# A change to a kernel

A Trainium2 kernel in Tile. Each change is traced through the code before it is run; then its result is given, and at the end why.

## The inputs

From the reference program:

~~~python
D_MODEL = 2048
BATCH = 1
SEQ = 512
DEPTH = 1
CHUNK = 64
N_META = 16
D_RWKV = 1024
RWKV_HEAD = 64
N_RWKV_HEADS = D_RWKV // RWKV_HEAD
D_DECAY_LORA = 64
D_AAA_LORA = 64
D_CONV = 1024
CONV_GROUP = 64
CONV_WIDTH = 3
RMS_EPS = 1e-6
LNX_EPS = 64e-5
RW_COLS = 4 * D_RWKV + D_DECAY_LORA + D_AAA_LORA
CV_COLS = 4 * D_CONV
IN_COLS = RW_COLS + CV_COLS
D_MIX = D_RWKV + D_CONV
kernel_name = "hymba_rwkv7_shortconv_block"
_drawn_inputs = setup_inputs
def setup_inputs(seed: int = 0) -> dict:
    key = jax.random.key(seed)
    ks = jax.random.split(key, 20)
    f32 = jnp.float32
    x = jax.random.normal(ks[0], (BATCH, SEQ, D_MODEL), f32)
    meta_tokens = jax.random.normal(ks[1], (N_META, D_MODEL), f32)
    norm_in_g = 1.0 + 0.05 * jax.random.normal(ks[2], (DEPTH, D_MODEL), f32)
    w_in = jax.random.normal(ks[3], (DEPTH, D_MODEL, IN_COLS), f32) * D_MODEL ** -0.5
    mu_shift = jax.random.uniform(ks[4], (DEPTH, RW_COLS), f32)
    w0 = jax.random.uniform(ks[5], (DEPTH, D_RWKV), f32, minval=-6.0, maxval=1.0)
    w_lora_up = jax.random.normal(ks[6], (DEPTH, D_DECAY_LORA, D_RWKV), f32) * D_DECAY_LORA ** -0.5
    a0 = 0.1 * jax.random.normal(ks[7], (DEPTH, D_RWKV), f32)
    a_lora_up = jax.random.normal(ks[8], (DEPTH, D_AAA_LORA, D_RWKV), f32) * D_AAA_LORA ** -0.5
    k_k = 0.85 + 0.05 * jax.random.normal(ks[9], (DEPTH, D_RWKV), f32)
    k_a = 1.0 + 0.05 * jax.random.normal(ks[10], (DEPTH, D_RWKV), f32)
    r_k = 0.1 * jax.random.normal(ks[11], (DEPTH, N_RWKV_HEADS, RWKV_HEAD), f32)
    lnx_g = 1.0 + 0.05 * jax.random.normal(ks[12], (DEPTH, D_RWKV), f32)
    lnx_b = 0.01 * jax.random.normal(ks[13], (DEPTH, D_RWKV), f32)
    conv_w = jax.random.normal(ks[14], (DEPTH, CONV_WIDTH, D_CONV), f32) * CONV_WIDTH ** -0.5
    w_out = jax.random.normal(ks[15], (DEPTH, D_MIX, D_MODEL), f32) * D_MIX ** -0.5
    norm_f_g = 1.0 + 0.05 * jax.random.normal(ks[16], (D_MODEL,), f32)
    return {"x": x, "meta_tokens": meta_tokens, "norm_in_g": norm_in_g, "w_in": w_in,
            "mu_shift": mu_shift, "w0": w0, "w_lora_up": w_lora_up, "a0": a0,
            "a_lora_up": a_lora_up, "k_k": k_k, "k_a": k_a, "r_k": r_k,
            "lnx_g": lnx_g, "lnx_b": lnx_b, "conv_w": conv_w, "w_out": w_out,
            "norm_f_g": norm_f_g}
def setup_inputs(seed=0):
    import zlib
    import numpy as np
    out = dict(_drawn_inputs(seed))
    spreads = {}
    factors = {'w_lora_up': 3.754,
     'a0': 5.063,
     'k_k': 12.272,
     'k_a': 3.761,
     'lnx_g': 3.981,
     'lnx_b': 28.445}
    for name, (base, spread) in spreads.items():
        noise = np.random.default_rng([zlib.crc32(name.encode()), seed]).standard_normal(out[name].shape)
        drawn = base * np.exp(spread * noise) if base else spread * noise
        out[name] = __import__('jax').numpy.asarray(drawn.astype(out[name].dtype))
    for name, factor in factors.items():
        out[name] = (out[name] * factor).astype(out[name].dtype)
    return out
~~~

## The kernel

This version passes the check below. Parts that the changes do not touch are left out, as marked.

~~~python
from contextlib import ExitStack, nullcontext
import numpy as np
import concourse.bass as bass
import concourse.tile as tile
from concourse import mybir
from concourse._compat import with_exitstack
F32 = mybir.dt.float32
F32R = mybir.dt.float32r
I32 = mybir.dt.int32
AF = mybir.ActivationFunctionType
ALU = mybir.AluOpType
AX = mybir.AxisListType
PSUM = bass.MemoryType.PSUM
DRAM = bass.MemoryType.DRAM
P = 128
DM = 2048
KT = DM // P
SEQ = 512
META = 16
L = SEQ + META
CH = 64
NCH = SEQ // CH + 1
LP = NCH * CH
NPAIR = 8
ALPHA = -0.3032653298563167
RMS_EPS = 1e-6
LNX_EPS = 64e-5
C_ID, C_GM, C_BM, C_ON = 0, 128, 384, 512
C_N = 513
V_NG, V_MU, V_W0, V_A0, V_KK, V_KA, V_LG, V_LB, V_RK, V_CW = 0, 16, 49, 57, 65, 73, 81, 89, 97, 105
V_N = 129
BLK = CH * 16 + 16
OPW = 6 * CH
O_A, O_B, O_R, O_X = (0, 128), (64, 192), 256, 320
SCR = NCH * 8 * BLK + 64
FW = dict(
# ... lines 37 to 39 left out
AHEAD, WEIGHTS = 6000, 3000
# ... lines 41 to 61 left out
LX = 576
OUT_SHIFT = 40
def shift_of(what, i, part):
    if what == "out":
        return OUT_SHIFT
    if what in ("B", "gc"):
        return 16
    return 32
@with_exitstack
def hymba_kernel(ctx: ExitStack, tc: tile.TileContext, xt, xtok, front, w_in, w_out, pv, lup, cst, msk, gf, out):
    nc = tc.nc
    ctx.enter_context(tc.manual_schedule(engines={mybir.EngineType.PE}))
    cp = ctx.enter_context(tc.tile_pool(name="cp", bufs=1))
    dp = ctx.enter_context(tc.tile_pool(name="dp", bufs=2, space=DRAM))
    wp = ctx.enter_context(tc.tile_pool(name="wp", bufs=3))
    pvt = cp.tile([P, V_N], F32, name="pvt")
    cs = cp.tile([P, C_N], F32, name="cs")
    mhalf = cp.tile([P, 8], F32, name="mhalf")
# ... lines 80 to 82 left out
    opd = [dp.tile([NCH * P * OPW], F32, tag=f"opd{j}", name=f"opd{j}", bufs=1) for j in range(NPAIR)]
    rbd = [dp.tile([P, SEQ], F32, tag=f"rbd{j}", name=f"rbd{j}", bufs=1) for j in range(NPAIR)]
    gated = [dp.tile([P, SEQ], F32, tag=f"gated{j}", name=f"gated{j}", bufs=1) for j in range(NPAIR)]
    vd = dp.tile([NCH * P * NPAIR * CH], F32, tag="vd", name="vd", bufs=1)
    bd = dp.tile([(NCH - 1) * P * NPAIR * P], F32, tag="bd", name="bd", bufs=1)
    yd = dp.tile([2 * NPAIR * CH, SEQ], F32, tag="yd", name="yd", bufs=1)
    mixd = {j: dp.tile([P, SEQ], F32, tag=f"mixd{j}", name=f"mixd{j}", bufs=1) for j in range(NPAIR, KT)}
    def col(off, i=0):
        return pvt[:, off + i : off + i + 1]
    def rsqrt(y, v):
        nc.gpsimd.tensor_tensor(out=y, in0=v, in1=mhalf[:, 0 : v.shape[1]], op=ALU.pow)
# ... lines 94 to 105 left out
    N_IN = len(stream)
# ... lines 107 to 109 left out
    def parts_of(kind, name):
        t = wp.tile([P, 2 * 512 + 64], F32R, tag="hl", name=name, bufs=6)
        o = shift_of(*kind)
        return t[:, o : o + 512], t[:, o + 512 : o + 1024]
    def kind_of(j):
        if j >= N_IN:
            return "out", 0, 0
        return plan[j % 4] + (j // 4 * 2,) if j < 8 else plan[j // 2] + (j % 2 * 2,)
    def split_w(q, rq, eng):
        what, i, half = kind_of(q // 2)
        hi, lo = parts_of((what, i, half + q % 2), f"w{q}")
        nc.scalar.copy(hi, rq)
        low[q] = eng.tensor_tensor(out=lo, in0=rq, in1=hi.bitcast(F32), op=ALU.subtract).ins
        quarters[q] = (hi, lo)
    def prefetch(upto):
        while state["next"] < min(upto, len(stream) if chain else N_IN):
            j = state["next"]
            raw = chain[j - N_IN] if j >= N_IN else wp.tile([P, 1024], F32, tag="raw", name=f"wr{j}", bufs=3)
            state["dma"] = nc.sync.dma_start(raw, stream[j]).ins
            with tc.high_priority(offset=WEIGHTS):
                for q in range(2):
                    split_w(2 * j + q, raw[:, q * 512 : (q + 1) * 512], nc.vector)
            state["next"] = j + 1
    keep = ctx.enter_context(tc.tile_pool(name="keep", bufs=1, side="right"))
    ph2 = ExitStack()
    cq = ph2.enter_context(tc.tile_pool(name="cq", bufs=1, side="right", reuse_waits="tile"))
    ph1 = ExitStack()
    xp = ph1.enter_context(tc.tile_pool(name="xp", bufs=1))
    xh = xp.tile([P, KT, LX], F32R, name="xh")
    xl = xp.tile([P, KT, LX], F32R, name="xl")
    rs = xp.tile([P, L], F32, name="rs")
    rst = xp.tile([P, 4], F32, name="rst")
    rsx = cq.tile([P, 2 * META], F32, name="rsx")
    la = cq.tile([P, 2, L], F32R, name="la")
    omm = xp.tile([P, 33], F32, name="omm")
    hv = xp.tile([P, 6, 8], F32, name="hv")
    hl = cp.tile([P, 2, 8], F32, name="hl")
    smask = cq.tile([P, NCH, CH], F32, name="smask")
    pm = ph1.enter_context(tc.tile_pool(name="pm", bufs=4, space=PSUM))
    pz = ph1.enter_context(tc.tile_pool(name="pz", bufs=2, space=PSUM))
    pi = ph1.enter_context(tc.tile_pool(name="pi", bufs=1, space=PSUM))
    scr_x = [dp.tile([SCR], F32, tag=f"sx{b}", name=f"sx{b}", bufs=1) for b in range(2)]
    tp = ph1.enter_context(tc.tile_pool(name="tp", bufs=1))
    def tr(name, dt=F32):
        return cq.tile([P, LP], dt, tag="tr", name=name, bufs=5)
    def tm(name):
        return tp.tile([P, LP], F32, tag="tm", name=name, bufs=3)
    warm = tp.tile([P, 1], F32, name="warm")
    nc.gpsimd.memset(warm, 0.0)
    cold = tp.tile([P, P], F32, tag="tm", name="cold", bufs=3)
    nc.vector.memset(cold, 0.0)
    pwarm = pi.tile([P, 512], F32, tag="ser", name="pwarm")
    for n in range(8):
        nc.tensor.matmul(pwarm[:, n % 4 * P : n % 4 * P + P], cold, cold, start=True, stop=True)
    accd = cq.tile([P, L], F32, tag="k", name="accd")
    raw = {}
    def view(tag, n):
        dims = {
            "v": [P, LP], "vs": [P, NCH, CH], "ar": [P, NCH, 2, CH], "bk": [P, NCH, 3, CH], "g": [P, SEQ],
            "r0": [P, SEQ], "xT0": [P, NCH, CH], "xT1": [P, NCH, CH], "e1": [P, NCH, CH + 1], "bt": [P, 2, NCH - 1, CH],
        }.get(tag, [P, 2, NCH, P])
        t = cq.tile(dims, F32, tag=tag, name=f"in_{tag}", bufs=2 if tag[0:2] == "xT" else 1)
        return bass.AP(tensor=t.tensor, offset=t.offset, ap=[list(t.ap[0]), [1, n]])
    def load_x(tag, a, n):
        t = view(tag, n * L)
        nc.sync.dma_start(t.rearrange("p (k l) -> p k l", k=n), xt[:, a : a + n, :])
        for k in range(n):
            raw[a + k] = t[:, k * L : (k + 1) * L]
    def split_x(kt, cols=slice(0, L)):
        gain = ng[:, kt : kt + 1]
        nc.scalar.activation(xh[:, kt, cols], raw[kt][:, cols], AF.Copy, scale=gain)
        return nc.vector.scalar_tensor_tensor(
            out=xl[:, kt, cols], in0=raw[kt][:, cols], scalar=gain, in1=xh[:, kt, cols].bitcast(F32),
            op0=ALU.mult, op1=ALU.subtract,
        ).ins
    def square_x(kt, first=False):
        sq = accd if first else tr(f"sqx{kt}")[:, 0:L]
        nc.scalar.activation(sq, raw[kt], AF.Square)
        if not first:
            nc.vector.tensor_tensor(out=accd, in0=accd, in1=sq, op=ALU.add)
    def load_w(n, tag):
        t = view(tag, 512)
        nc.sync.dma_start(t, stream[n][:, 512:1024])
        return t
    def split_piece(n, a, t):
        hi, lo = quarters[2 * n]
        cols = slice(a, a + t.shape[1])
        nc.scalar.copy(hi[:, cols], t)
        nc.vector.tensor_tensor(out=lo[:, cols], in0=t, in1=hi[:, cols].bitcast(F32), op=ALU.subtract)
# ... lines 199 to 278 left out
    FULL = ((0, 272), (272, L))
    TAIL = ((14, 272), (272, L))
    REAL = ((META, L),)
    HALF, EX = META + SEQ // 2, 2 * META
    WIDE = {"full": (L + EX, L, L + META + 2), "tail": (L + 4, L, L + 2)}
    def copy_meta():
        for o, x, a, b in ((0, xh, META - 2, META), (2, xl, META - 2, META), (4, xh, 0, META - 2), (META + 2, xl, 0, META - 2)):
            nc.scalar.copy(xh[:, :, L + o : L + o + b - a], x[:, :, a:b].bitcast(F32))
    def copy_scale():
        for o, a, b in ((0, META - 2, META), (2, META - 2, META), (4, 0, META - 2), (META + 2, 0, META - 2)):
            nc.scalar.copy(rsx[:, o : o + b - a], rs[:, a:b])
        nc.scalar.copy(rst, rsx[:, 0:4])
# ... lines 291 to 317 left out
    def banks(ranges, name, pool, tag):
        return [pool.tile([P, b - a], F32, tag=tag, name=f"ps_{name}_{r}") for r, (a, b) in enumerate(ranges)]
    def next_banks():
        what, i = plan[state["tile"] + 1]
        return [pm.tile([P, 512], F32, tag="main", name=f"ps_{what}{i}_{r}") for r in range(2)]
# ... lines 323 to 337 left out
    def scaled(ranges, ps, dst, base):
        if len(ranges) == 2 and ps[0].shape[1] == SEQ // 2:
            n = ps[1].shape[1] - SEQ // 2
            e = (tp if n == 4 else cq).tile([P, n], F32, tag=f"ex{n}", name="ex", bufs=2)
# ... lines 342 to 356 left out
    def shift_full(ps, m, name, dst):
        pr = tp.tile([P, L + 1], F32, tag="pr", name=f"pr_{name}", bufs=2)
        nc.gpsimd.memset(pr[:, 0:1], 0.0)
        scaled(FULL, ps, pr, -1)
        sh = tm(f"sh_{name}")[:, 0:L]
        nc.scalar.activation(sh, pr[:, 0:L], AF.Copy, scale=col(V_MU, m))
        for (a, b), d in dst:
            nc.vector.scalar_tensor_tensor(
                out=d, in0=pr[:, a + 1 : b + 1], scalar=omm[:, m : m + 1], in1=sh[:, a:b], op0=ALU.mult, op1=ALU.add
            )
    def shift_real(ps, m, name, dst):
        pr = tp.tile([P, L + 1], F32, tag="pr", name=f"pr_{name}", bufs=2)
        scaled(TAIL, ps, pr, 14)
        sh = tm(f"sh_{name}")[:, 0:SEQ]
        nc.scalar.activation(sh, pr[:, 1 : SEQ + 1], AF.Copy, scale=col(V_MU, m))
        nc.vector.scalar_tensor_tensor(
            out=dst, in0=pr[:, 2 : SEQ + 2], scalar=omm[:, m : m + 1], in1=sh, op0=ALU.mult, op1=ALU.add
        )
    def padded(t):
        return (((0, META), t[:, 0:META]), ((META, L), t[:, CH:LP]))
    def gate(g, name):
        th = tm(f"th_{name}")[:, 0:SEQ]
        nc.scalar.activation(th, g, AF.Tanh, scale=0.5)
        nc.vector.scalar_tensor_tensor(out=g, in0=th, scalar=1.0, in1=g, op0=ALU.add, op1=ALU.mult)
    def use_lora(ps):
        pre = tm("lora_pre")[:, 0:L]
        shift_full(ps, 32, "lora", (((0, L), pre),))
        th = tr("lora_th")[0:64, 0:L]
        al = tr("lora_al")[0:64, 0:L]
        nc.scalar.activation(th, pre[0:64], AF.Tanh)
        nc.vector.tensor_copy(al, pre[64:128])
        for j, t in enumerate((th, al)):
            nc.scalar.copy(la[0:64, j], t)
            nc.vector.tensor_tensor(out=la[64:128, j], in0=t, in1=la[0:64, j].bitcast(F32), op=ALU.subtract)
    got = {}
    def behind_of(what):
        return tc.issue_after(state.pop(what)) if what in state else nullcontext()
    def use(what, i, ps):
        if what == "lora":
            use_lora(ps)
        elif what in ("k", "v"):
            t = cq.tile([P, LP], F32, tag=what, name=f"{what}{i}")
# ... lines 399 to 401 left out
        elif what in ("r", "g"):
            t = cq.tile([P, SEQ], F32, tag=f"r{i % 2}" if what == "r" else "g", name=f"{what}{i}")
            shift_real(ps, tile_of[what] + i, f"{what}{i}", t)
            if what == "g":
                gate(t, f"r{i}")
                later(20000 if i % 2 else 8000, lambda: nc.sync.dma_start(gated[i], t))
            got[what, i] = t
        elif what == "C":
# ... lines 410 to 412 left out
        elif what == "h":
# ... lines 414 to 418 left out
            cv = tp.tile([P, SEQ], F32, tag="cw", name=f"cv{i}")
# ... lines 420 to 428 left out
        elif what == "B":
            b = tm(f"b{i}")[:, 0:SEQ] if i else tp.tile([P, SEQ], F32, tag="bg", name="b0")
            scaled(REAL, ps, b, META)
            got[what, i] = b
            if i:
                nc.gpsimd.tensor_tensor(out=got["h", i], in0=got["h", i], in1=b, op=ALU.mult)
        else:
            cv = got["h", i]
            g = tm(f"gc{i}")[:, 0:SEQ] if i < NPAIR - 1 else tp.tile([P, SEQ], F32, tag="bg", name=f"gc{i}")
            with behind_of("split"):
                scaled(REAL, ps, g, META)
            gate(g, f"c{i}")
            o = direct.get(8 + i, cv)
            nc.vector.scalar_tensor_tensor(out=o, in0=cv, scalar=0.5, in1=g, op0=ALU.mult, op1=ALU.mult)
            if o is cv:
                later(9000, lambda: nc.sync.dma_start(mixd[8 + i], cv), False)
        ready.add((what, i))
    ready = set()
    direct = {}
    def token_scale_sums():
        pss = pi.tile([P, 8], F32, tag="misc", name="pss")
        for j, (a, b) in enumerate(((0, 128), (128, 256), (256, 384), (384, 512), (512, L))):
            nc.tensor.matmul(pss[0 : b - a, j : j + 1], accd[:, a:b], cs[:, C_ON : C_ON + 1], start=True, stop=True)
        var = tp.tile([P, 3, 8], F32, tag="nv", name="var0")
        nc.gpsimd.memset(var[:, 0], 1.0)
        for a, b, n in ((0, 4, P), (4, 5, META)):
            nc.vector.tensor_scalar(
                out=var[:n, 0, a:b], in0=pss[:n, a:b], scalar1=1.0 / DM, scalar2=RMS_EPS, op0=ALU.mult, op1=ALU.add
            )
        rsqrt(var[:, 1], var[:, 0])
        yb = cq.tile([P, 5, P], F32, tag="gt0", name="yb")
        nc.gpsimd.tensor_copy(yb, var[:, 1, 0:5].unsqueeze(2).to_broadcast([P, 5, P]))
        return yb
    def token_scale(yb, part):
        prs = pi.tile([P, 512], F32, tag="misc", name="prs")
        if part == 0:
            for j in range(4):
                nc.tensor.transpose(prs[:, j * P : (j + 1) * P], yb[:, j], ident)
            nc.vector.tensor_copy(rs[:, 0:512], prs)
        else:
            nc.tensor.transpose(prs[:, 0:META], yb[0:META, 4], ident[0:META, 0:META])
            nc.vector.tensor_copy(rs[:, 512:L], prs[:, 0:META])
            copy_scale()
            copy_meta()
    def mains():
# ... lines 474 to 476 left out
        pd = [pi.tile([P, SEQ], F32, tag="ser", name="ps_B0")]
        four = ((pa, FULL), (pb, FULL), (pc, TAIL), (pd, REAL))
        for k in range(4):
            for n, (ps, rg) in enumerate(four):
                if k == n == 0:
                    hi, lo = quarters[0]
                    for ww, xx, first in ((hi, xh, True), (lo, xh, False), (hi, xl, False)):
                        for p, (a, b) in zip(ps, rg):
                            nc.tensor.matmul(p, ww[:, 0:P], xx[:, 0, a:b], start=first, stop=False)
                            yield (b - a) * 0.43
                    continue
# ... lines 488 to 519 left out
    clock = [0.0]
    def later(ns, fn, waits=True):
        pending.append((clock[0] + ns, fn, waits))
        pending.sort(key=lambda e: e[0])
    def run_pending(upto):
        while pending and pending[0][0] <= upto:
            fn = pending.pop(0)[1]
            with tc.issue_after(state["dma"]):
                fn()
    def flush():
        held = [e for e in pending if not e[2]]
        pending[:] = [e for e in pending if e[2]]
        run_pending(float("inf"))
        pending[:] = held
    def step():
        t = next(flow, None)
        if t is None:
            run_pending(float("inf"))
        else:
            clock[0] += t
            run_pending(clock[0])
        return t
    def fill(ns):
        while ns > 0:
            seen = len(ready)
            t = step()
            if t is None:
                return
            ns -= t
            if len(ready) > seen:
                ns += FW["evac"]
    def until(*key):
        while key not in ready:
            step()
    def low_rank(i, j, up, w0, name, pad):
# ... lines 555 to 557 left out
        for a, b in ((0, 272), (272, L)):
            z = pz.tile([P, b - a], F32, tag="tz", name=f"{name}_{a}")
            nc.tensor.matmul(z, hi[:, j], la[:, j, a:b], start=True, stop=False)
            nc.tensor.matmul(z, lo[:, j], la[:, j, a:b], start=False, stop=True)
            with tc.high_priority(offset=AHEAD):
# ... lines 563 to 565 left out
                else:
                    nc.scalar.activation(t[:, 5 * CH : LP], z, AF.Tanh, bias=w0, scale=0.5)
            fill(FW["lora"])
        return t
    def ahead():
        return tc.high_priority(offset=AHEAD)
    def c3(t):
        return t.rearrange("p (c s) -> p c s", s=CH)
    def lora_up(i):
        raw = cq.tile([P, 2, P], F32, tag="lur", name=f"lur{i}")
        hi = cq.tile([P, 2, P], F32R, tag="luh", name=f"luh{i}")
        lo = cq.tile([P, 2, P], F32R, tag="lul", name=f"lul{i}")
        nc.sync.dma_start(raw, lup[i])
        nc.scalar.copy(hi, raw)
        nc.vector.tensor_tensor(out=lo, in0=raw, in1=hi.bitcast(F32), op=ALU.subtract)
        return hi, lo
    heads = [(h, slice(64 * h, 64 * h + 64), slice(64 - 64 * h, 128 - 64 * h)) for h in range(2)]
    place = [(i % 2) * 4 + i // 2 for i in range(NPAIR)]
    dd = keep.tile([P, NCH, NPAIR], F32, name="dd")
    def spot(i, row, rows_n, c0, cn, step, o, n):
        d = opd[i]
        return bass.AP(
            tensor=d.tensor, offset=d.offset + (c0 * P + row) * OPW + o, ap=[[OPW, rows_n], [step * P * OPW, cn], [1, n]]
        )
    def stash(i, src, o, n, row=0, rows_n=P, c0=0, cn=NCH, step=1):
        nc.sync.dma_start(spot(i, row, rows_n, c0, cn, step, o, n), src)
    def behind(dst, src):
        with tc.issue_after(state["dma"]):
            nc.sync.dma_start(dst, src)
    def stash_later(ns, *a):
        later(ns, lambda: stash(*a))
    def second_level(z):
        return [t[:, 256:512].rearrange("p (q k s) -> p q k s", q=2, s=32) for t in z]
    def prepare(i):
# ... lines 600 to 602 left out
        ar = cq.tile([P, NCH, 2, CH], F32, tag="ar", name=f"ar{i}")
        bk = cq.tile([P, NCH, 3, CH], F32, tag="bk", name=f"bk{i}")
        e1 = cq.tile([P, NCH, CH + 1], F32, tag="e1", name=f"e1{i}")
        up = lora_up(i)
        fill(FW["start"] if i else 6700)
        tz = low_rank(i, 0, up, hv[:, 0, i : i + 1], f"tz{i}", -1.0)
        ta = low_rank(i, 1, up, hv[:, 1, i : i + 1], f"ta{i}", 0.0)
# ... lines 610 to 641 left out
        nc.scalar.activation(sq, k, AF.Square, scale=col(V_KK, i))
        fill(FW["gram_b" if p else "gram"] + FW["meta"].get(i, 0))
        late = state["step"] > 48
        early = None
        if not p and "levels" in state:
            assert late
            early = next_banks()
            state["out"] = state["levels"].pop(0)(second_level(early))
        gt = cq.tile([P, 2, NCH, P], F32, tag=f"gt{p}", name=f"gt{i}")
        nc.gpsimd.memset(gt[:, :, 0, META:P], 0.0)
        def gram(z, c, c0):
            for h, hs, ho in heads:
                nc.tensor.matmul(
                    z[h][:, c - c0],
                    bk[hs, c, h : h + 2, :].rearrange("p a s -> p (a s)"),
                    ar[hs, c].rearrange("p a s -> p (a s)"),
                    start=True, stop=True,
                )
# ... lines 660 to 685 left out
        def sums_of(z):
            return head_sums(z[0][:, 96 : 96 + NS], sq, NS), head_sums(z[1][:, 96 : 96 + P], r, P)
        def head_sums(z, x, n):
            for j in range(4):
                nc.tensor.matmul(
                    z[32 * j : 32 * j + 32], cs[:, C_BM + 48 : C_BM + 80], x[:, j * n : (j + 1) * n],
                    start=True, stop=True, tile_position=(0, 32 * j),
                )
            return z
        def masked(z, c0, c1):
            with ahead():
                for h in range(2):
                    nc.vector.tensor_tensor(
                        out=gt[:, h, c0:c1],
                        in0=z[h],
                        in1=gmask[:, h].unsqueeze(1).to_broadcast([P, c1 - c0, P]),
                        op=ALU.mult,
                    )
        NS = LP // 4
# ... lines 705 to 708 left out
        za = [pz.tile([P, 4, P], F32, tag="tz", name=f"g{i}_1_{h}") for h in range(2)]
        zc = [pi.tile([P, 4, P], F32, tag=("misc", "ser")[h], name=f"g{i}_5_{h}") for h in range(2)]
# ... lines 711 to 715 left out
        masked(zc, 5, 9)
        fill(FW["gram2"] - FW["meta"].get(i, 0) + FW["misc"])
        bt = cq.tile([P, 2, NCH - 1, CH], F32, tag="bt", name=f"bt{i}")
        for a in range(2):
            nc.vector.transpose(bt[:, a], bk[:, 0 : NCH - 1, a])
        sg = dp.tile([SCR], F32, tag="sg", name=f"sg{i}")
        sn = dp.tile([2 * LP], F32, tag="sn", name=f"sn{i}")
        sx = scr_x[i % 2]
        def rows(t, h):
            slots = ((0, 0, NCH),) if h == 0 else ((NCH, 1, NCH - 1), (2 * NCH - 1, 0, 1))
            return [
                (c, n, bass.AP(tensor=t.tensor, offset=t.offset + o * 4 * BLK, ap=[[CH, CH], [4 * BLK, n], [1, CH]]))
                for o, c, n in slots
            ]
        def blocks(t):
            return bass.AP(tensor=t.tensor, offset=t.offset, ap=[[BLK, 8 * NCH], [CH, 16], [1, 16]])
# ... lines 732 to 736 left out
        NB = 8 * NCH
        d = cq.tile([NB, 256], F32, tag="d", name=f"d{i}").rearrange("p (s t) -> p s t", t=16)
        stash_later(1500, i, ar[:, :, 1], O_R, CH)
        for h, hs, ho in heads:
# ... lines 741 to 743 left out
        nd = cq.tile([NB, 16], F32, tag="nd", name=f"nd{i}")
# ... lines 745 to 747 left out
        sb = dp.tile([32 * SEQ], F32, tag="sb", name=f"sb{i}")
        copies = bass.AP(tensor=sb.tensor, offset=sb.offset, ap=[[P, 4], [SEQ, 32], [1, P]])
        spread = bass.AP(tensor=sb.tensor, offset=sb.offset, ap=[[SEQ, 32], [0, 4], [1, SEQ]])
        later(1000, lambda: nc.sync.dma_start(copies, nb))
        later(5000, lambda: nc.sync.dma_start(r, spread))
        y = cq.tile([NB, 256], F32, tag="y", name=f"y{i}").rearrange("p (s t) -> p s t", t=16)
        nc.gpsimd.memset(y, 0.0)
# ... lines 755 to 759 left out
        tt = cq.tile([NB, 64], F32, tag="tt", name=f"tt{i}")
# ... lines 761 to 763 left out
        def sub(x, r0, c0, dims):
            return bass.AP(tensor=x.tensor, offset=x.offset + r0 * 16 + c0, ap=[list(x.ap[0])] + dims)
# ... lines 766 to 786 left out
        xT = cq.tile([P, NCH, CH], F32, tag=f"xT{p}", name=f"xT{i}", bufs=2)
        xo = cq.tile([P, 4, 32], F32, tag=f"xo{p}", name=f"xo{i}", bufs=2)
        e1_, e12, e2_, uq, yq = (
            cq.tile([P, n], F32, tag=f"e{t}", name=f"e{t}{i}") for t, n in (("11", 64), ("12", 256), ("22", 256), ("u", 64), ("y", 64))
        )
        yy = dp.tile([64 * 256], F32, tag="yy", name=f"yy{i}")
        def corners(t, o, n):
            return bass.AP(tensor=t.tensor, offset=t.offset + 4 * BLK + 16 + o, ap=[[2 * BLK, 32], [CH, n], [1, 16]])
        def load_corner():
            nc.sync.dma_start(e12[0:32].rearrange("p (s t) -> p s t", t=16), corners(sg, 0, 16))
        def put_small():
            nc.sync.dma_start(yy.rearrange("(p f) -> p f", f=256), yf[4:68])
        def put_diagonal():
            nc.sync.dma_start(blocks(sx), y)
        def load_parts():
            nc.sync.dma_start(e1_, bass.AP(tensor=yy.tensor, offset=yy.offset, ap=[[64, 4], [512, 32], [1, 64]]))
            nc.sync.dma_start(e2_, bass.AP(tensor=yy.tensor, offset=yy.offset + 256, ap=[[0, 4], [512, 32], [1, 256]]))
        def copy_parts():
            for q in range(1, 4):
                nc.scalar.copy(e12[32 * q : 32 * q + 32], e12[0:32])
        def product(a, b, o, q):
            pq = cq.tile([P, 512], F32, tag="pq", name=f"pq{i}").rearrange("p (i j k) -> p i j k", i=2, j=16)
            nc.vector.tensor_tensor(
                out=pq, in0=sub(a, 2 * q, 0, [[16, 2], [0, 16], [1, 16]]),
                in1=sub(b, 0, 0, [[0, 2], [1, 16], [16, 16]]), op=ALU.mult,
            )
            nc.vector.tensor_reduce(
                out=o[:, 32 * q : 32 * q + 32].rearrange("p (i j) -> p i j", i=2), in_=pq, op=ALU.add, axis=AX.X
            )
        def put_parts():
            for q in range(4):
                nc.gpsimd.dma_start(
                    corners(sx, 4 * q * CH, 4), yq[32 * q : 32 * q + 32].rearrange("p (s t) -> p s t", t=16)
                )
        def load_inverse():
            for h, hs, ho in heads:
                for c, n, t in rows(sx, h):
                    nc.sync.dma_start(xT[hs, c : c + n], t)
                nc.sync.dma_start(
                    xo[96 - 64 * h : 128 - 64 * h],
                    bass.AP(
                        tensor=sx.tensor, offset=sx.offset + (NCH * h or 1) * 4 * BLK + 32 * CH + 32,
                        ap=[[CH, 32], [8 * BLK, 4], [1, 32]],
                    ),
                )
        corner, inverse = (9500, {1: 17000, 3: 13800}.get(i, 10800)) if p else (21000, 20500)
        join, gap = ((inverse + 6000, 2200) if i < 4 else (14500, 700)) if p else (31500, 2500)
        later(corner, load_corner)
        later(corner + 4500, copy_parts)
        later(inverse, put_small)
        later(inverse + 2500, load_parts)
        later(inverse + 6000, put_diagonal)
        for n, (a, b, o) in enumerate(((e1_, e12, uq), (uq, e2_, yq))):
            for q in range(2):
                later(join + gap * (2 * n + q), lambda a=a, b=b, o=o, q=q: product(a, b, o, q))
        later(join + 4 * gap, put_parts)
        later(join + 4 * gap + (13000 if p else 5500), load_inverse)
        for h, hs, ho in heads:
            for b in range(2):
                for a in range(2):
                    later(9000 + 900 * (4 * h + 2 * b + a), lambda h=h, b=b, a=a: nc.sync.dma_start(
                        bass.AP(
                            tensor=bd.tensor,
                            offset=bd.offset + (h ^ a) * (NCH - 1) * CH * NPAIR * P + place[i] * P + 64 * h + 32 * b,
                            ap=[[NPAIR * P, 32], [32 * NPAIR * P, 2 * NCH - 2], [1, 32]],
                        ),
                        bt[64 * h + 32 * b : 64 * h + 32 * b + 32, a].rearrange("p c (t s) -> p (c t) s", s=32),
                    ))
        until("v", i)
        v = got["v", i]
        def bonus_rows():
            assert ("v", i + 1) not in ready
            with tc.issue_after(low[max(low)]):
                nc.vector.tensor_tensor(out=r, in0=r, in1=v[:, CH:LP], op=ALU.mult)
        wait = 12000 if p else 9500 if i else 10500
        later(wait, bonus_rows)
        later(wait + 12000, lambda: nc.sync.dma_start(rbd[i], r))
        fill(FW["v"])
        vs = cq.tile([P, NCH, CH], F32, tag="vs", name=f"vs{i}")
        nc.vector.transpose(vs.rearrange("p c s -> p (c s)"), v)
        for b in range(4):
            for t in range(2):
                later((16500 if p else 14000) + (1300 if p else 1000) * (2 * b + t), lambda b=b, t=t: nc.sync.dma_start(
                    bass.AP(
                        tensor=vd.tensor,
                        offset=vd.offset + (64 * (1 - b // 2) + 32 * t) * NPAIR * CH + place[i] * CH + 32 * (b % 2),
                        ap=[[NPAIR * CH, 32], [P * NPAIR * CH, NCH], [1, 32]],
                    ),
                    vs[32 * b : 32 * b + 32, :, 32 * t : 32 * t + 32],
                ))
        fill(FW["vt"])
        return dict(gt=gt, xT=xT, xo=xo, i=i)
    def invert(two):
        first = two[0]["i"]
        both = range(2)
        fill(FW["solve"] + FW["more"].get(first, 0) + FW["tr"] + FW["lev"])
        quads = [(h, slice(64 * h, 64 * h + 32), slice(64 * h + 32, 64 * h + 64)) for h in range(2)]
        other = [slice(96, 128), slice(32, 64)]
        xm = [cq.tile([P, NCH - 1, 32], F32, tag=f"xm{q}", name=f"xm{two[q]['i']}") for q in both]
        def turn():
            with ahead():
                for q in both:
                    nc.vector.transpose(xm[q], two[q]["xT"][:, 1:NCH, 0:32])
        fill(FW["cp"])
        if first < NPAIR - 2:
            fill(FW["tr"])
            later(6000, turn)
        else:
            turn()
            fill(FW["tr"])
        def level_a(z):
            for q in both:
                for k in range(4):
                    for e, c in ((0, 2 * k + 2), (1, 2 * k + 1)):
                        for h, lo, hi in quads:
                            nc.tensor.matmul(
                                z[e][other[h] if e else hi, q, k], two[q]["gt"][lo, h, c, 32:CH],
                                xm[q][lo, c - 1], start=True, stop=True,
                            )
            return lambda: take_a(z)
        def take_a(z):
            tm_[:] = [cq.tile([P, 2, 4, 32], F32, tag=f"tm{e}", name=f"tm{first}_{e}") for e in both]
            with ahead():
                for e in both:
                    for h, lo, hi in quads:
                        nc.scalar.copy(tm_[e][hi], z[e][hi])
        def level_b(z):
            for q in both:
                xT, xo = two[q]["xT"], two[q]["xo"]
                for k in range(4):
                    for h, lo, hi in quads:
                        nc.tensor.matmul(
                            z[0][lo, q, k], tm_[0][hi, q, k], xT[hi, 2 * k + 2, 32:CH], start=True, stop=True
                        )
                    for h, lo, hi in quads:
# ... lines 922 to 925 left out
        def take_b(z):
            with ahead():
                for q in both:
                    for e in both:
                        for h, lo, hi in quads:
                            nc.vector.tensor_copy(two[q]["xT"][lo, 2 - e : NCH : 2, 32:CH], z[e][lo, q])
            later(5500, put_inverse)
        def put_inverse():
            for t in two:
                if t["i"] % 2 == 0:
                    stash(t["i"], t["xT"], O_X, CH)
                else:
                    for h, hs, ho in heads:
                        stash(t["i"], t["xT"][hs], O_X, CH, 64 - 64 * h, 64)
        tm_ = []
        if first < NPAIR - 2:
            state["levels"] = [level_a, level_b]
            fill(2 * FW["lev"] - 3000 + FW["out"])
            return
        for level in (level_a, level_b):
            level([pz.tile([P, 2, 4, 32], F32, tag="tz", name=f"{level.__name__}{first}_{e}") for e in both])()
            fill(FW["lev"] if level is level_a else FW["begin"] - 5000)
    def load_chunk(ch, c, pairs, ops):
        def load(i):
            t = ch.tile([P, OPW], F32, tag=f"ct{i}", name=f"ct{i}_{c}", bufs=3 if i < 4 else 2)
            nc.sync.dma_start(t, spot(i, 0, P, c, 1, 1, 0, OPW))
            ops[c, i] = t
        return [lambda i=i: load(i) for i in pairs]
    def load_shared(ch, c, ops):
        n = CH * NPAIR * CH
        uv = ch.tile([P, 2, NPAIR, CH], F32, tag="uv", name=f"uv{c}", bufs=3)
        bw = ch.tile([P, NPAIR, 2, CH], F32, tag="bw", name=f"bw{c}", bufs=2) if c < NCH - 1 else None
        ops[c] = uv, bw
        def load_v(h):
            ho = heads[h][2]
            nc.sync.dma_start(
                uv[ho, h], vd[(2 * c + h) * n : (2 * c + h + 1) * n].rearrange("(s j d) -> s j d", j=NPAIR, d=CH)
            )
        def load_b(h):
            nc.sync.dma_start(
                bw[heads[h][1]].rearrange("p j h d -> p (j h d)"),
                bass.AP(
                    tensor=bd.tensor, offset=bd.offset + (h * (NCH - 1) + c) * CH * NPAIR * P,
                    ap=[[NPAIR * P, CH], [1, NPAIR * P]],
                ),
            )
        loads = [lambda h=h: load_v(h) for h in range(2)]
        return loads + ([lambda h=h: load_b(h) for h in range(2)] if bw is not None else [])
    def spaced(start, step, loads):
        for n, load in enumerate(loads):
            later(start + step * n, load)
    def recur(ch):
        ops = {}
        for c in range(2):
            for load in load_chunk(ch, c, range(NPAIR), ops) + load_shared(ch, c, ops):
                load()
            if c == 0:
                fill(5000)
        every = [(k, e, h) for k in range(4) for e in range(2) for h in range(2)]
        states = {}
# ... lines 986 to 1002 left out
        for c in range(NCH):
            last = c == NCH - 1
            uv, bw = ops[c]
            z = [pz.tile([P, 2, 4, CH], F32, tag="tz", name=f"rz{c}_{e}") for e in range(2)]
# ... lines 1007 to 1013 left out
            pn = ch.tile([P, 2, 4, CH], F32, tag="pn", name=f"pn{c}", bufs=2)
# ... lines 1015 to 1018 left out
            if c > 1:
                zy = [pi.tile([P, 4, CH], F32, tag=tag, name=f"zy{c}_{tag}") for tag in ("ser", "misc")]
                outputs(c - 1, zy)
            else:
                fill(FW["p"])
            for k, e, h in every:
                _, hs, ho = heads[h]
# ... lines 1026 to 1035 left out
            if zy:
                norm(ch, zy, c - 1)
            fill(FW["u"])
            if last:
                norm(ch, outputs(c, [z[e][:, 0] for e in range(2)]), c)
                fill(FW["s"] + FW["mid"])
                break
            for k, e, h in every:
# ... lines 1044 to 1048 left out
            st = ch.tile([P, NPAIR, CH], F32, tag="st", name=f"st{c}", bufs=2)
# ... lines 1050 to 1061 left out
            states[c + 1] = st
            fill(FW["s"] + FW["mid"] + (FW["p"] if c else 0))
    def norm(ch, zs, c):
        nv = ch.tile([P, 4, NPAIR], F32, tag="nv", name=f"nv{c}", bufs=2)
        yc = ch.tile([P, NPAIR, CH], F32, tag="yc", name=f"yc{c}", bufs=2)
        yt = ch.tile([P, NPAIR * CH], F32, tag="yt", name=f"yt{c}", bufs=2)
        def spread(j):
            return nv[:, j].unsqueeze(2).to_broadcast([P, NPAIR, CH])
# ... lines 1070 to 1082 left out
        nc.vector.transpose(yt, yc.rearrange("p j s -> p (j s)"))
        def put():
            for b in range(4):
                nc.sync.dma_start(
                    bass.AP(
                        tensor=yd.tensor,
                        offset=yd.offset + (b // 2) * NPAIR * CH * SEQ + (c - 1) * CH + 32 * (b % 2),
                        ap=[[SEQ, 32], [32 * SEQ, 2 * NPAIR], [1, 32]],
                    ),
                    yt[32 * b : 32 * b + 32].rearrange("p (t s) -> p t s", s=32),
                )
        later(10500, put)
    for i in range(0, NPAIR, 2):
        invert([prepare(i), prepare(i + 1)])
# ... lines 1097 to 1099 left out
    with tc.tile_pool(name="ch", bufs=1, side="right", reuse_waits="tile") as ch:
        recur(ch)
    pp = ctx.enter_context(tc.tile_pool(name="pp", bufs=1, side="right", reuse_waits="tile"))
    mix = [pp.tile([P, 4, SEQ], F32, tag=f"R{m}", name=f"mix{m}") for m in range(4)]
# ... lines 1104 to 1107 left out
    gp = pt.enter_context(tc.tile_pool(name="gp", bufs=1, side="right", reuse_waits="tile"))
    parts = {}
    HT = SEQ // 2
    T0, T1 = slice(0, HT), slice(HT, SEQ)
    def split_mix(j):
        n = HT if j < NPAIR else SEQ
        parts[j] = [pp.tile([P, n], F32R, name=f"m{a}{j}") for a in range(2)]
        mh, ml = parts[j]
        raw = mix[j // 4][:, j % 4]
        if j < NPAIR:
            rb = gp.tile([P, SEQ], F32, tag="rb", name=f"rb{j}", bufs=3)
            gg = gp.tile([P, SEQ], F32, tag="gg", name=f"gg{j}", bufs=3)
# ... lines 1120 to 1134 left out
    def quarter(k, tk, q):
        return mix[2 * k + q][:, :, tk]
    def sums(q):
        a11, a21, a12, a22 = quarter(0, T0, q), quarter(0, T1, q), quarter(1, T0, q), quarter(1, T1, q)
        nc.vector.tensor_tensor(out=a22, in0=a22, in1=a21, op=ALU.subtract)
        nc.vector.tensor_tensor(out=a21, in0=a11, in1=a21, op=ALU.subtract)
        nc.vector.scalar_tensor_tensor(out=a11, in0=a22, scalar=-1.0, in1=a11, op0=ALU.mult, op1=ALU.subtract)
        nc.vector.scalar_tensor_tensor(out=a12, in0=a11, scalar=-1.0, in1=a12, op0=ALU.mult, op1=ALU.subtract)
    for j in range(NPAIR, NPAIR + 4):
        split_mix(j)
        fill(FW["last"])
    run_pending(float("inf"))
    for j in range(NPAIR):
        split_mix(j)
        fill(FW["mix"])
    sums(0)
    pt.close()
    px = ctx.enter_context(tc.tile_pool(name="px", bufs=1, side="right", reuse_waits="tile"))
    def new_chain(half, g):
        return (px if g < 3 else pw).tile([P, 1024], F32, tag=f"X{g}", name=f"x{half}{g}")
# ... lines 1155 to 1164 left out
    pw = ctx.enter_context(tc.tile_pool(name="pw", bufs=1, reuse_waits="tile"))
    po = ctx.enter_context(tc.tile_pool(name="po", bufs=8, space=PSUM, reuse_waits="tile"))
    ssq = pw.tile([P, 4, 5], F32, name="ssq")
    fv = pw.tile([P, 4, 3], F32, name="fv")
    sform = {
        (f, q): [pw.tile([P, 4, HT], F32R, tag=f"{f}{q}{a}", name=f"{f}{q}{a}") for a in range(2)]
        for q in range(2) for f in forms
    }
    xa = [pw.tile([P, 1024], F32, name=f"xa{t}") for t in range(4)]
    def split_form(f, q):
        k, tk = forms[f]
        x = mix[k + q][:, :, tk]
        hi, lo = sform[f, q]
        nc.scalar.copy(hi, x)
        nc.vector.tensor_tensor(out=lo, in0=x, in1=hi.bitcast(F32), op=ALU.subtract)
    LEFT = {"M1": 0, "M2": T0, "M7": "S3", "Q6": "S5", "P5": "S1", "P4": T1, "M3": "S4"}
# ... lines 1181 to 1186 left out
    U = {unit: u for u, unit in enumerate(units)}
    right, straight, last_low = {}, {}, {}
    def left(prod, jj, part, s):
        w = LEFT[prod]
        tk = slice(s * P, (s + 1) * P)
        if isinstance(w, str):
            return sform[w, jj // 4][part][:, jj % 4, tk]
        if w == 0:
            return parts[jj][part][:, tk]
        return parts[NPAIR + jj][part][:, w][:, tk]
    def rows_of(half, k, col, g):
        return w_out[2 * half + col, 4 * k + g]
    def begin_chain(half, g):
        if half or g == 3:
            chain[g] = new_chain(half, g)
        nc.sync.dma_start(chain[g], rows_of(half, 0, 0, g))
    def request(half, k, col, g):
        t = wp.tile([P, 1024], F32, tag="raw", name=f"wo{half}{k}{col}{g}", bufs=3)
        state["dma"] = nc.sync.dma_start(t, rows_of(half, k, col, g)).ins
        straight[half, k, col, g] = t
    def add_by_transfer(half, k, col, g):
        nc.gpsimd.dma_start(chain[g], rows_of(half, k, col, g), accum_op=ALU.add)
    def add(t, *block):
        x, y = straight[block], t()
        nc.vector.tensor_tensor(out=y, in0=y, in1=x, op=ALU.add)
    def add_behind(t, *block):
        with tc.issue_after(last_low["M7", block[-1]]):
            add(t, *block)
# ... lines 1215 to 1228 left out
    def here(t, n):
        return xa[t][:, n * 512 : (n + 1) * 512] if n < 2 else xb[n - 2][:, t]
    def onto(t, n, ps, op):
        h = here(t, n)
        nc.vector.tensor_tensor(out=h, in0=h, in1=ps, op=op)
    def squares(t, n, part=None):
        o = slice(0, 512) if part is None else slice(256 * part, 256 * part + 256)
        sq = pw.tile([P, 512], F32, tag="sqj", name=f"sqj{n}_{t}_{part}")
        j = (0, 1, 3, 2)[n] + (part or 0)
        nc.scalar.activation(sq[:, o], here(t, n)[:, o], AF.Square, scale=DM**-0.5, accum_out=ssq[:, t, j : j + 1])
    def gain(t, n, eng, o=slice(0, 512)):
        h = here(t, n)[:, o]
        eng.tensor_tensor(out=h, in0=h, in1=gfb[:, n * 512 : (n + 1) * 512][:, o], op=ALU.mult)
    def product(unit, bank, s_):
        half, prod, g = unit
        for s in s_:
            for q in range(2):
                jj = 2 * g + q
                hi, lo = right[unit, q]
                for n, (m, w) in enumerate(((0, hi), (1, hi), (0, lo))):
                    nc.tensor.matmul(
                        bank[s], left(prod, jj, m, s), w, start=(jj == 0 and n == 0), stop=(jj == 7 and n == 2)
                    )
    shared = []
    def close(half, prod, z):
        n = 2 * half
        if prod == "M1":
            shared[:] = [pw.tile([P, 512], F32, tag=f"sh{s}", name=f"sh{half}{s}") for s in range(2)]
# ... lines 1257 to 1282 left out
    def at(u, fn, *args):
        calls.setdefault(max(u, -1), []).append((fn, args))
    def load_xa(t):
        behind(xa[t], xtok[t * P : (t + 1) * P, 0:1024])
    xb, gfs = [], []
    def load_xb(m):
        xb.append(pp.tile([P, 4, 512], F32, tag=f"R{2 + m}", name=f"xb{m}"))
        c = 1024 + 512 * m
        behind(xb[m], xtok[:, c : c + 512].rearrange("(t p) c -> p t c", p=P))
    def load_gain():
        gfs.append(pp.tile([P, 4, 512], F32, tag="R0", name="gfb").rearrange("p a b -> p (a b)"))
        behind(gfs[0], gf.partition_broadcast(P))
    def gain(t, n, eng, o=slice(0, 512)):
        h = here(t, n)[:, o]
        eng.tensor_tensor(out=h, in0=h, in1=gfs[0][:, n * 512 : (n + 1) * 512][:, o], op=ALU.mult)
    def split_home(g):
        f = ("S1", "S3", "S4", "S5")[g]
        tiles = [
            pw.tile([P, 4, HT], F32R, tag=f"{f}0{a}", name=f"home{g}{a}").rearrange("p a b -> p (a b)") for a in range(2)
        ]
        split_unit(
            (1, "M2", g), passing(1, 1, 0, g),
            [(tiles[0][:, 512 * q : 512 * q + 512], tiles[1][:, 512 * q : 512 * q + 512]) for q in range(2)],
        )
    def passing(*block):
        return lambda: straight[block]
    def chained(g):
        return lambda: chain[g]
# ... lines 1311 to 1349 left out
    def gains(g, ns):
        with tc.issue_after(last_low[g]):
            for n in ns:
                gain(n // 2, n % 2, nc.vector)
# ... lines 1354 to 1359 left out
    LATE = {"M1": 2, "M7": 2, "M3": 2, "Q6": 3}
    z = {}
    for u, unit in enumerate(units):
# ... lines 1363 to 1367 left out
        if g == 0:
            z[prod] = [po.tile([P, 512], F32, tag="o", name=f"{prod}{half}{s}") for s in range(2)]
        product(unit, z[prod], range(2))
        if g == 3:
            at(u + LATE.get(prod, 1), close, half, prod, z[prod])
    for u in sorted(calls):
        for fn, args in calls[u]:
            fn(*args)
    gfb = gfs[0]
    def row_part(t, n):
        w = fv[:, t, 0:1]
        nc.vector.tensor_reduce(out=w, in_=ssq[:, t, 0:n], op=ALU.add, axis=AX.X)
        nc.vector.tensor_scalar(out=w, in0=w, scalar1=RMS_EPS, scalar2=None, op0=ALU.add)
    scales = {}
    def row_scale(t, n, eng=nc.gpsimd):
        f = fv[:, t]
        w, v, r = f[:, 0:1], f[:, 1:2], f[:, 2:3]
        eng.tensor_scalar(out=v, in0=ssq[:, t, n : n + 1], scalar1=w, scalar2=None, op0=ALU.add)
        rsqrt(r, v)
        scales[t] = r
    def finish(t, ns):
        r = scales[t]
        o = out[t * P : (t + 1) * P]
        for n in ns:
            if n:
                x, a, b = here(t, n), 512 * n, 512 * n + 512
                nc.vector.scalar_tensor_tensor(out=x, in0=x, scalar=r, in1=gfb[:, a:b], op0=ALU.mult, op1=ALU.mult)
            else:
                x, a, b = xa[t], 0, 1024
                nc.scalar.activation(x, x, AF.Copy, scale=r)
            nc.sync.dma_start(o[:, a:b], x)
# ... lines 1399 to 1402 left out
        def scale(n, part, on_act=False):
            x = here(t, n)[:, part]
            if (n, part) == (2, R0):
                cols = slice(1024 + part.start, 1024 + part.stop)
                nc.vector.scalar_tensor_tensor(out=x, in0=x, scalar=r, in1=gfb[:, cols], op0=ALU.mult, op1=ALU.mult)
            elif on_act:
                nc.scalar.activation(x, x, AF.Copy, scale=r)
            else:
                nc.vector.tensor_scalar(out=x, in0=x, scalar1=r, scalar2=1.0, op0=ALU.mult, op1=ALU.mult)
        def send(n, part, eng):
            eng.dma_start(o[:, 512 * n + part.start : 512 * n + part.stop], here(t, n)[:, part])
# ... lines 1414 to 1424 left out
    with tc.manual_schedule(engines={mybir.EngineType.DVE, mybir.EngineType.Activation, mybir.EngineType.Pool}):
        end = po.tile([P, 512], F32, tag="o", name="end")
# ... lines 1427 to 1440 left out
        ends = [po.tile([P, 256], F32, tag="o", name=f"end{part}") for part in range(2)]
        for part in range(2):
# ... lines 1443 to 1451 left out
            if part:
                sq = pw.tile([P, 512], F32, tag="sqj", name="sq_end")
# ... lines 1454 to 1466 left out
def _layout(i):
# ... lines 1468 to 1477 left out
    def cols(a):
        return np.asarray(a).reshape(-1, P).T
    def swapped(a, first, last):
        a = np.array(cols(a))
        a[:, first:last] = np.roll(a[:, first:last], CH, 0)
        return a
    cw = np.asarray(i["conv_w"])[0]
# ... lines 1485 to 1493 left out
    lup = np.concatenate([lup, lup], 0).transpose(1, 0, 2, 3)
    first = [w[m, :, 0:512].reshape(P, 4, P) for m in (32, 8, 0, 33)]
    front = [pv[:, V_NG : V_NG + KT], first[0][:, 0], xt[:, 0]] + [t[:, 0] for t in first[1:]]
    front += [xt[:, 1]] + [t[:, 1] for t in first] + [t[:, 2:4].reshape(P, 256) for t in first] + [xt[:, 2], xt[:, 3]]
    front = np.concatenate(front, 1)
    cst, msk = _constants()
# ... lines 1500 to 1502 left out
def kernel(**inputs):
# ... lines 1504 to 1507 left out
    for name, a in _layout(inputs).items():
        a = np.ascontiguousarray(a)
        arrays[f"in_{name}_dram"] = a
        args.append(
            nc.dram_tensor(f"in_{name}_dram", a.shape, mybir.dt.from_np(a.dtype), kind="ExternalInput").ap()
        )
    args.append(nc.dram_tensor("out_0_dram", (SEQ, DM), F32, kind="ExternalOutput").ap())
# ... lines 1515 to 1519 left out
~~~

## The check

Each version is built for the chip and then run in the instruction-level simulator with its race detector on. The run must end, and the outputs must be finite and agree with the reference within bounds. A version can fail by a data race, a semaphore race, a deadlock, NaN or inf, wrong values, a read of memory that it has not written, or a refusal by the build. The simulator fills memory that was never written with NaN and refuses most reads of bytes that still belong to an earlier tile. Tile gives a tile its slot at its first write; tiles of one tag take their slots in the order in which the code first writes them, while other ready work may be reordered; a deadlock over slots is found when the kernel is built.

## Change 1, to the kernel above

~~~diff
--- before.py
+++ after.py
@@ -444,6 +444,7 @@
                 later(9000, lambda: nc.sync.dma_start(mixd[8 + i], cv), False)
         ready.add((what, i))
     ready = set()
+    loaded = set()
     direct = {}
     def token_scale_sums():
         pss = pi.tile([P, 8], F32, tag="misc", name="pss")
@@ -819,28 +820,32 @@
                     corners(sx, 4 * q * CH, 4), yq[32 * q : 32 * q + 32].rearrange("p (s t) -> p s t", t=16)
                 )
         def load_inverse():
+            loaded.add(i)
+            queue = nc.scalar if i in (5, 7) else nc.sync
             for h, hs, ho in heads:
                 for c, n, t in rows(sx, h):
-                    nc.sync.dma_start(xT[hs, c : c + n], t)
-                nc.sync.dma_start(
+                    queue.dma_start(xT[hs, c : c + n], t)
+                queue.dma_start(
                     xo[96 - 64 * h : 128 - 64 * h],
                     bass.AP(
                         tensor=sx.tensor, offset=sx.offset + (NCH * h or 1) * 4 * BLK + 32 * CH + 32,
                         ap=[[CH, 32], [8 * BLK, 4], [1, 32]],
                     ),
                 )
-        corner, inverse = (9500, {1: 17000, 3: 13800}.get(i, 10800)) if p else (21000, 20500)
-        join, gap = ((inverse + 6000, 2200) if i < 4 else (14500, 700)) if p else (31500, 2500)
+        corner, inverse, operands, join, gap, put, load = {
+            1: (9500, 17000, 19500, 23000, 2200, 35500, 44500), 3: (9500, 13800, 19300, 19800, 3500, 34000, 43500),
+            5: (9500, 10800, 13300, 13300, 700, 16800, 26500),
+        }.get(min(i, 5) if p else 0, (21000, 20500, 23000, 31500, 2500, 41500, 47000))
         later(corner, load_corner)
         later(corner + 4500, copy_parts)
         later(inverse, put_small)
-        later(inverse + 2500, load_parts)
+        later(operands, load_parts)
         later(inverse + 6000, put_diagonal)
         for n, (a, b, o) in enumerate(((e1_, e12, uq), (uq, e2_, yq))):
             for q in range(2):
                 later(join + gap * (2 * n + q), lambda a=a, b=b, o=o, q=q: product(a, b, o, q))
-        later(join + 4 * gap, put_parts)
-        later(join + 4 * gap + (13000 if p else 5500), load_inverse)
+        later(put, put_parts)
+        later(load, load_inverse)
         for h, hs, ho in heads:
             for b in range(2):
                 for a in range(2):
@@ -884,6 +889,7 @@
         other = [slice(96, 128), slice(32, 64)]
         xm = [cq.tile([P, NCH - 1, 32], F32, tag=f"xm{q}", name=f"xm{two[q]['i']}") for q in both]
         def turn():
+            assert {first, first + 1} <= loaded
             with ahead():
                 for q in both:
                     nc.vector.transpose(xm[q], two[q]["xT"][:, 1:NCH, 0:32])
@@ -892,6 +898,7 @@
             fill(FW["tr"])
             later(6000, turn)
         else:
+            fill(3500)
             turn()
             fill(FW["tr"])
         def level_a(z):
~~~

### Trace

1. The diff, hunk by hunk.
 - A Python set `loaded` is created beside `ready`. It holds no device memory.
 - `load_inverse` adds `i` to it, and its DMAs from `sx` into `xT` and `xo` go to `nc.scalar` for pairs 5 and 7.
 - The times of `load_corner`, `copy_parts`, `put_small`, `load_parts`, `put_diagonal`, the four `product` calls, `put_parts` and `load_inverse` come from a table with three entries and a default. Buffers include `e12`, `e11`, `e22`, `eu`, `ey`, DRAM `yy` and `sx`, `xT`, `xo`.
 - `turn` asserts that both pairs are loaded.
 - The last `invert` gains `fill(3500)` before `turn()`.

2. Can `loaded` be used before it exists? It is bound in the kernel body, and the closures run later, from `prepare` and `invert`. The new locals `operands`, `put` and `load` are only unpacked in `prepare`; the `load` of `load_chunk` and the `put` of `norm` live in other functions. Closed.

3. Is the ACT queue legal for the moved DMAs? They are plain fp32 DRAM-to-SBUF copies with no cast, transpose or accumulate, and the Trainium skill's DMA page puts plain transfers issued from ACT on HWDGE. The same page says that two DMAs through one engine are not ordered, so the order must come from semaphores: `sx` is written by `put_diagonal` (sync) and `put_parts` (gpsimd) and read here, all through the tile `sx`, so Tile supplies those waits. `issue_after(state["dma"])` adds its edge only on the engine of that instruction, which is SP, so the ACT DMAs do not carry that edge. Nothing waits in a cycle on the printed lines.

4. Table selection. `min(i, 5) if p else 0` gives 1, 3, 5, 5 for pairs 1, 3, 5, 7 and 0 for even pairs (the left-out lines define `p`, which the tags and the old expression use as the odd flag). Key 0 is absent, so the default applies: 21000, 20500, 23000, 31500, 2500, 41500, 47000. The old formulas gave corner 21000, inverse 20500, operands 23000, join 31500, put 31500 + 10000 = 41500 and load 47000. Even pairs are unchanged.

5. How are pending calls ordered? `pending.append((clock[0] + ns, fn, waits))`, then `pending.sort(key=lambda e: e[0])`. The sort is stable, and `run_pending` pops index 0. No `step` lies between the `later` calls of this group, so they share one `clock[0]`, and the offsets alone decide the trace order, ties going to the call made first. `run_pending(float("inf"))` keeps that order too.

6. Pair 1 by hand. Corner 9500, copy_parts 14000, put_small 17000, load_parts 19500, products 23000, 25200, 27400, 29600, put_diagonal 23000, put_parts 35500, load 44500. Every producer precedes its reader. At the 23000 tie, `put_diagonal` and the first product share no written buffer.

7. Pair 3 by hand. Corner 9500, copy_parts 14000, put_small 13800, load_parts 19300, put_diagonal 19800, products 19800, 23300, 26800, 30300, put_parts 34000, load 43500. The order holds here as well.

8. Pair 5 by hand. Corner 9500, put_small 10800, load_parts 13300, products 13300, 14000, 14700, 15400, copy_parts 9500 + 4500 = 14000, put_diagonal 16800, put_parts 16800, load 26500.
 - Tie at 13300: `later(operands, load_parts)` was called before the product loop, so `e1_` and `e2_` are written before the first product in trace order.
 - Tie at 16800: `put_diagonal` was queued before `put_parts`, so it still comes first.
 - `copy_parts` at 14000 follows the first product at 13300. The old join for this pair was 14500, after 14000.

9. Does the first product need `copy_parts`? It runs `product(e1_, e12, uq, 0)`. Its second operand is `sub(b, 0, 0, [[0, 2], [1, 16], [16, 16]])`, and `sub` starts the pattern with `list(x.ap[0])`, the whole 128-partition dimension of `e12`. So it reads all 256 columns on partitions 0 to 127.

10. Who writes those bytes? `load_corner` writes `e12[0:32]` only. `copy_parts` writes `e12[32 * q : 32 * q + 32]` for q = 1, 2, 3, which is partitions 32 to 127. The tile is created in the printed lines just above, and everything from there through the scheduling is printed; no other line writes it. Could Tile hold the product back for `copy_parts`? Dependencies follow the order in which the code traces accesses, so a write traced later gives only a write-after-read edge: the copy waits for the product. Could `fill` granularity merge the two? If one step passes both times, the product is still popped first. The read of partitions 32 to 127 therefore comes ahead of its writer on every schedule.

11. What lies there? Tag `e12` has the pool's `bufs=1`, and the tile of pair 5 takes the slot at `load_corner`'s first write. Partitions 32 to 127 of that slot were last written by the `e12` of pair 4, through its own `copy_parts`. These bytes belong to an earlier tile, which the simulator refuses to let a read take. Without that refusal the numbers would be finite and wrong, but the check stops at the read. The second product ties with `copy_parts` at 14000 and comes after it, since the copy was queued first; only q = 0 is hit. Pair 7 uses the same tuple and repeats it.

12. Remaining places. The `turn` assert depends on `FW`, whose values are left out. For the first pair the odd load moved 300 earlier; for the second it moved 1900 later, from 41600 to 43500, and the margin cannot be formed from the printed lines. For the last pair the load moved from 30300 to 26500 and `fill(3500)` adds room. The assert itself emits no instruction, and the fill only advances other traced work.

13. Weighing. A refused assert for the second pair is possible but not shown. The certain fault is the table entry for pairs 5 and 7: the join of 13300 lies before the `copy_parts` time of 14000, so a vector multiply reads 96 partitions of `e12` before this tile has written them. The forecast is a refused read of another tile's bytes.

Verdict before the run: it reads memory that it has not written, or goes out of bounds (chance of passing: 4 in 100).

### Result

The version read memory that it had not written, or went out of bounds.

~~~text
RuntimeError: Attempt to read data for sbuf tensor e125_5523 (id: 558) accessed memory that's potentially conflicting with
  - e124_4853 (line 791, id: 496)
~~~

## Trying a fix

Steps 8 to 11 found this fault: `e125_5523` is the `e12` of pair 5, `e124_4853` (line 791 is its own) that of pair 4. A repair must put `copy_parts` ahead of the first product; a join of 14000 does so, for pair 7 too.

~~~diff
--- before.py
+++ after.py
@@ -835,5 +835,5 @@
         corner, inverse, operands, join, gap, put, load = {
             1: (9500, 17000, 19500, 23000, 2200, 35500, 44500), 3: (9500, 13800, 19300, 19800, 3500, 34000, 43500),
-            5: (9500, 10800, 13300, 13300, 700, 16800, 26500),
+            5: (9500, 10800, 13300, 14000, 700, 16800, 26500),
         }.get(min(i, 5) if p else 0, (21000, 20500, 23000, 31500, 2500, 41500, 47000))
         later(corner, load_corner)
~~~

`copy_parts` and the first product now tie at 14000, and the stable sort keeps the copy, queued first, in front. The products come at 14000, 14700, 15400 and 16100, after `load_parts` at 13300 and before `put_parts` at 16800. The failing run got past the build, so the assert in `turn` held, and no load time moves. No tile is added. A fault hidden behind the refused read, such as one in the ACT-queue loads, remains the main risk. Chance of passing: 90 in 100.

The patched version passed the check.

The patched version passed, so the order of `copy_parts` before the first product is confirmed for pairs 5 and 7; it was not run on a chip. The patch cures the fault. It gives up 700 of the 1200 by which the change moved `join` forward from 14500, and it rests on a tie at 14000 that the stable sort settles by call order. The ACT-queue loads, the assert and `fill(3500)` ran only together with the rest.

## Why change 1 failed

The deciding rule is Tile's: its dependencies follow the order in which the code traces accesses, so a write traced later cannot feed an earlier read. In the kernel before the change, pairs 5 and 7 had `copy_parts` at 9500 + 4500 = 14000 and the first product at 14500, and that margin of 500 was all that protected the read. A chip would be harmed as well (not run): with the program built in that order, the multiply takes pair 4's values on 96 partitions and `uq` comes out wrong.

The trace in hindsight. Steps 8, 9 and 10 decided the case and hold: the times of pair 5, the read of all 128 partitions, and `copy_parts` as the writer of partitions 32 to 127. Step 11 named the pair 4 tile that the message reports. Step 12 left the new assert open because the values of `FW` are left out; the message is a read error in a running program, so the build had got past every assert traced. The trace established no second fault, and the pass of the patched version showed none.

To carry over. When a change replaces formulas for deferred calls with a table of times, list each consumer's time against every producer of the bytes it reads, including those whose time is still computed from another entry, such as `corner + 4500`.
